# A change to a kernel

A Trainium2 kernel in raw Bass. Each change is traced through the code before it is run; then its result is given, and at the end why.

## The inputs

From the reference program:

~~~python
D_MODEL = 1024
BATCH = 1
SEQ = 256
DEPTH = 2
DEC_BATCH = 8
DEC_SEQ = 1
PAST_LEN = 256
PAGE_SIZE = 128
F32 = jnp.float32
EPS = 1e-6
POOL_WIDTH = D_MODEL // 4
POOL_GROUPS = 4
POOL_GROUP_WIDTH = POOL_WIDTH // POOL_GROUPS
POOL_WINDOWS = (2, 4, 8, 16)
POOL_PREV = max(POOL_WINDOWS) - 1
DIFF_HEADS = 4
DIFF_HEAD_DIM = D_MODEL // 16
DIFF_V_DIM = 2 * DIFF_HEAD_DIM
QK_WIDTH = DIFF_HEADS * 2 * DIFF_HEAD_DIM
ATTN_WIDTH = DIFF_HEADS * DIFF_V_DIM
Q_BLOCK = 128
SSM_WIDTH = D_MODEL // 4
SSM_GROUP_CH = 16
SSM_GROUPS = SSM_WIDTH // SSM_GROUP_CH
SSM_STATE = 64
DT_MIN = 0.001
DT_MAX = 0.1
IN_WIDTH = POOL_WIDTH + 2 * QK_WIDTH + ATTN_WIDTH + SSM_WIDTH
MIX_WIDTH = POOL_WIDTH + ATTN_WIDTH + SSM_WIDTH
NUM_BUCKETS = 32
MAX_EXACT = NUM_BUCKETS // 2
MAX_DISTANCE = 128
N_EXPERTS = 64
TOP_K = 8
N_EXPERT_GROUPS = 8
TOPK_GROUPS = 4
D_EXPERT = D_MODEL // 4
D_SHARED = D_EXPERT
ROUTED_SCALE = 2.5
kernel_name = 'hybrid_pool_diffattn_s5_moe_step'
~~~

The reference program's inputs, by name, type and shape:

~~~text
x_prompt: float32 [1, 256, 1024]
x_sample: float32 [8, 1, 1024]
cache_k: float32 [21, 2, 128, 4, 128]
cache_v: float32 [21, 2, 128, 4, 128]
state_pool: float32 [8, 2, 15, 256]
state_ssm_re: float32 [8, 2, 16, 64]
state_ssm_im: float32 [8, 2, 16, 64]
page_table: int32 [8, 2]
c_prompt: float32 [1, 1024]
c_sample: float32 [8, 1024]
rel_bias: float32 [32, 4]
w_ada: float32 [2, 1024, 6144]
b_ada: float32 [2, 6144]
norm1_g: float32 [2, 1024]
norm2_g: float32 [2, 1024]
final_g: float32 [1024]
w_in: float32 [2, 1024, 2048]
w_out: float32 [2, 1024, 1024]
pool_w: float32 [2, 4, 64, 64]
pool_scale: float32 [2, 256]
lam_q1: float32 [2, 64]
lam_k1: float32 [2, 64]
lam_q2: float32 [2, 64]
lam_k2: float32 [2, 64]
subln_g: float32 [2, 128]
ssm_a_re: float32 [2, 16, 64]
ssm_a_im: float32 [2, 16, 64]
ssm_log_dt: float32 [2, 16]
ssm_b_re: float32 [2, 16, 64, 16]
ssm_b_im: float32 [2, 16, 64, 16]
ssm_c_re: float32 [2, 16, 16, 64]
ssm_c_im: float32 [2, 16, 16, 64]
ssm_d: float32 [2, 256]
glu_w: float32 [2, 256, 256]
glu_b: float32 [2, 256]
router_w: float32 [2, 1024, 64]
router_bias: float32 [2, 64]
exp_w_gate: float32 [2, 64, 1024, 256]
exp_w_up: float32 [2, 64, 1024, 256]
exp_w_down: float32 [2, 64, 256, 1024]
shared_w_gate: float32 [2, 1024, 256]
shared_w_up: float32 [2, 1024, 256]
shared_w_down: float32 [2, 256, 1024]
~~~

## The kernel

This version passes the check below. Parts that the changes do not touch are left out, as marked.

~~~python
import math
import numpy as np
import concourse.bass as bass
from concourse import mybir
F32 = mybir.dt.float32
I32 = mybir.dt.int32
U32 = mybir.dt.uint32
ACT = mybir.ActivationFunctionType
ALU = mybir.AluOpType
AX = mybir.AxisListType
P = 128
D = 1024
KD = D // P
DEPTH = 2
NP_ = 256
NS = 8
T = NP_ + NS
NC = 1 + NS
# ... lines 19 to 24 left out
PROJ = IN_W // P
# ... lines 26 to 29 left out
PAGES = PAST // PAGE
ROWS = NS * HEADS * 2
NE, TOPK, NG, TOPG = 64, 8, 8, 4
PG = NE // NG
assert TOPK == 8 and PG == 8
SCALE_R = 2.5
SEG = 2048
ADA_SEGS, IN_SEGS, OUT_SEGS = 6 * D // 256, IN_W // 256, D // 256
# ... lines 38 to 43 left out
WIDE_OUT = WIDE_IN + WIDE_ADA - ADA_RING
WIDE_SHARED = WIDE_OUT + 1
WIDE_FILLS = WIDE_SHARED + 1
NARROW_OUT = 2 * (ADA_RING - ADA_FIRST)
NARROW_SHARED = NARROW_OUT + OUT_SEGS - 1
NARROW_FILLS = NARROW_SHARED + 1
assert WIDE_FILLS % 2 == 0 and NARROW_FILLS % 2 == 0
B = 64
SPARE = T * TOPK // (B + 1)
BLOCKS = NE + SPARE
assert NE // 2 == SPARE == 32
SPARE_AT = [(9 * s + 2) % SPARE for s in range(SPARE)]
STEPS = [b for e in range(NE) for b in ([e, NE + SPARE_AT.index(e // 2)] if e % 2 == 1 else [e])]
assert sorted(STEPS) == list(range(BLOCKS))
NSTEP = len(STEPS)
NRAW, NDOWN, NX, NY = 5, 4, 8, 4
# ... lines 60 to 67 stand in the diff
SPARE_STEPS = [n for n in range(NSTEP) if STEPS[n] >= NE]
MAIN_DOWN = [[n for n in range(r, NSTEP, NDOWN) if STEPS[n] < NE] for r in range(NDOWN)]
TOP = 16384
PAD = 4096
assert BLOCKS * B < TOP and T * TOPK < PAD
NEG = -1e30
ROUND = 12582912.0
TWO_PI_A = 6.28125
TWO_PI_B = 2 * math.pi - 6.28125
R_BADA, R_N1, R_N2, R_PS, R_SD, R_GB, R_SUB, R_AR, R_AI = 0, 48, 56, 64, 66, 68, 70, 71, 79
R_ALL = R_AI + SC
BUCKET_COLS = NP_ + P + 1
K_ID = 0
K_INV = K_ID + P
K_T = K_INV + 2 * NP_
K_HALF = K_T + NP_
# ... lines 84 to 139 left out
class Signal:
    def __init__(self, sem, per_layer, first=0):
        self.sem, self.per_layer, self.first = sem, per_layer, first
    def by(self, layer, k):
        return layer * self.per_layer + self.first + k
    def parts(self):
        return [Signal(self.sem, self.per_layer, n) for n in range(self.per_layer)]
class Links:
    def __init__(self, eng, sem):
        self.eng, self.sem, self.made = eng, sem, 0
    def __call__(self, ins):
        self.wait(self.mark(ins))
    def mark(self, ins):
        self.made += 1
        ins.then_inc(self.sem, 1)
        return self.made
    def wait(self, link):
        self.eng.wait_ge(self.sem, link)
def program(nc, a, out):
# ... lines 159 to 166 left out
    def placed(name, of, first, shape, dt):
        return nc.alloc_sbuf_tensor_at(name, shape, dt, offset=places[of] + 4 * first)
    def sem(name):
        return keep(nc.semaphore(name))
    def sig(name, per_layer):
        return Signal(sem(name), per_layer)
    cst = sb("cst", [P, K_END])
    xT = sb("xT", [P, KD, T])
    hT = sb("hT", [P, KD, T])
    projT = sb("projT", [P, PROJ, T])
    mixT = sb("mixT", [P, KD, T])
    wide = sb("wide", [P, 2, 2, SEG])
    narrow = sb("narrow", [P, 2, SEG])
    vbuf = sb("vbuf", [P, 4, PAGES, 512])
    kbuf = sb("kbuf", [P, 2, PAGES, 512])
# ... lines 182 to 205 left out
    modT = sb("modT", [P, 48, NC])
    scA = sb("scA", [P, 2, KD, NC])
# ... lines 208 to 225 left out
    rstd = sb("rstd", [P, T])
# ... lines 227 to 231 left out
    ps = keep(nc.psum_tensor("ps", [P, 8, 512], F32))
    skew = nc.dram_tensor("skew", (HEADS * P * BUCKET_COLS,), F32, kind="Internal").ap()
    hrows = nc.dram_tensor("hrows", (T, D), F32, kind="Internal").ap()
    yrows_k = nc.dram_tensor("yrows_k", (T * TOPK, D), F32, kind="Internal").ap()
# ... lines 236 to 239 left out
    kspare = hT[:, :, :].rearrange("p k t -> p (k t)")[:, 0:2 * PAGES * 512].rearrange("p (j g n) -> p j g n", j=2, g=PAGES)
    kpages = [kbuf[:, 0], kbuf[:, 1], kspare[:, 0], kspare[:, 1]]
    vpages = [vbuf[:, 0], vbuf[:, 1], vbuf[:, 2], vbuf[:, 3], *kpages]
    xrows = projT[:, :, :].rearrange("p a b -> p (a b)")[:, 0:4 * D].rearrange("p (a b) -> p a b", a=4)
    skews = scratch[:, 0:HEADS * BUCKET_COLS].rearrange("p (h i) -> p h i", h=HEADS)
    modrow = scratch[:, 0:1024].rearrange("p (a b) -> p a b", a=2)
    modrow_late = placed("modrow_late", "cosT", 0, [P, 4, 512], F32)
# ... lines 247 to 264 left out
    pe64 = mixT[0:ROWS, 2:5, :].rearrange("p k t -> p (k t)")[:, 0:PAST + 1]
    comb = mixT[0:ROWS, 2:5, :].rearrange("p k t -> p (k t)")[:, 2 * T:2 * T + NS * HEADS]
    selb = oT[0:NS, :, :].rearrange("p a b -> p (a b)")[:, 0:NS * P].rearrange("p (b q) -> p b q", b=NS)
    relbs = placed("relbs", "mixT", HEADS * P, [32, NS, HEADS, 2], F32)
    relbw = mixT[0:32, :, :].rearrange("p a b -> p (a b)")[:, 0:HEADS * P].rearrange("p (h q) -> p h q", h=HEADS)
    span = 2 * (PREV + NP_)
    ue, win_a, win_b = (vflat[:, 2048 + n * span:2048 + (n + 1) * span].rearrange("p (c t) -> p c t", c=2) for n in range(3))
    pooled = mixT[:, 0:2, :]
# ... lines 273 to 277 left out
    pick_a = [scratch[:, ROW:ROW + TOPK * B].rearrange("p (k r) -> p k r", k=TOPK),
              *(placed(f"pick_a{n}", "oT", TOPK * B * n, [P, TOPK, B], F32) for n in range(2))]
    order = placed("order", "bbT", 0, [P, 3, NE], F32)
    spare_upto = placed("spare_upto", "bbT", 3 * NE, [P, NE], F32)[:, :]
    spare_e = placed("spare_e", "bbT", 4 * NE, [P, SPARE], F32)[:, :]
    rank8 = placed("rank8", "bbT", 4 * NE + SPARE, [P, 3, TOPK], F32)[:, :, :]
    kept = placed("kept", "rowsS", 0, [P, 3, NE], F32)[:, :, :]
    gate_of = placed("gate_of", "rowsS", 3 * NE, [P, TOPK, NE], F32)[:, :, :]
    spare_is = scratch[:, PICK:PICK + SPARE * NE].rearrange("p (o e) -> p o e", o=SPARE)
    silu, act, actT = (scratch[:, PICK + 256 * n:PICK + 256 * n + 256].rearrange("p (n f) -> p n f", n=2) for n in range(3))
    raw_at = [("vbuf", 0), ("kbuf", 0), ("wide", 0), ("projT", 0), ("wide", 2 * SEG)]
    raw = [placed(f"raw{n}", of, first, [P, 2, SEG], F32) for n, (of, first) in enumerate(raw_at)]
    down_at = [("narrow", 0), ("mixT", 0), ("narrow", SEG), ("hT", 0)]
    dn = [placed(f"dn{n}", of, first, [P, 2, D], F32) for n, (of, first) in enumerate(down_at)]
    xg = [placed(f"xg{n}", "cosT", 512 * n, [P, 512], F32) if n < 4 else
          placed(f"xg{n}", "scratch", PICK + 768 + 512 * (n - 4), [P, 512], F32) if n < 6 else
          placed(f"xg{n}", "rowsS", (TOPK + 3) * NE + 512 * (n - 6), [P, 512], F32) for n in range(NX)]
    xTs = [placed(f"xTs{n}", "oT", 512 * n, [P, KD, 2, 32], F32) for n in range(2)]
    ytok = [placed(f"ytok{n}", "rowsP", 512 * n, [P, 512], F32) for n in range(NY)]
    htok = placed("htok", "projT", 0, [P, 3, D], F32)
    idx_x = placed("idx_x", "decS", 0, [P, BLOCKS], U32)
    idx_y = placed("idx_y", "stS", 0, [P, BLOCKS], U32)
    idx_w = placed("idx_w", "prodm", 0, [P, SPARE], U32)
    gk = placed("gk", "prodm", SPARE, [P, 3, TOPK], F32)
    gsel = placed("gsel", "qk", 0, [NS * TOPK, NS], F32)
    gflat = placed("gflat", "qk", NS, [NS * TOPK, 1], F32)
    shared_p = rowsP[:, :, :].rearrange("p a b -> p (a b)").rearrange("p (c t) -> p c t", c=KD)
# ... lines 305 to 312 stand in the diff
    spares = cflat[:, 384:448]
    spare_row = cflat[:, 448:512]
    o8, b8, p8 = (cflat[:, 512 + 24 * n:536 + 24 * n].rearrange("p (t k) -> p t k", t=3) for n in range(3))
    idx_f = cflat[:, 592:592 + BLOCKS]
    spare_n, spare_m, when8 = (cflat[:, 1376 + 24 * n:1400 + 24 * n].rearrange("p (t k) -> p t k", t=3) for n in range(3))
    biased = cflat[:, 800:992].rearrange("p (t e) -> p t e", t=3)
    masked = cflat[:, 992:1184].rearrange("p (t e) -> p t e", t=3)
    pairs = cflat[:, 1184:1376].rearrange("p (t g e) -> p t g e", t=3, g=NG)
    pairs2 = cflat[:, 1376:1568].rearrange("p (t g e) -> p t g e", t=3, g=NG)
    g8 = cflat[:, 1568:1760].rearrange("p (t g e) -> p t g e", t=3, g=NG)
    start_loaded = sem("start_loaded")
    pages_loaded = sem("pages_loaded")
    start_ready = sem("start_ready")
    start_zeroed = sem("start_zeroed")
    start_copied_a = sem("start_copied_a")
    start_vector = sem("start_vector")
# ... lines 329 to 338 left out
    rows_copied, mag_in, crow_ready, lam_sums = sig("params_vector", 4).parts()
# ... lines 340 to 343 left out
    dt_ready, mag_ready, lam_exp = sig("params_scalar", 3).parts()
# ... lines 345 to 364 left out
    dec_turned, dec_weights, dec_o_turned, sam_made = sig("dec_tensor", 4).parts()
    dec_exp, dec_o_copied = sig("dec_scalar", 2).parts()
# ... lines 367 to 379 left out
    chosen_ready, sh_act, rows_ready, spare_ready, sh_added, gk_ready, gsel_ready, sam_added = \
        sig("route_vector", 8).parts()
# ... lines 382 to 391 left out
    gelu_ready, glu_gate = sig("ssm_scalar", 2).parts()
    pool_sample, st_ready, y_ready, ssm_mixed, dec_scored, dec_max, comb_ready, w32_ready, o_ready, o_root = \
        sig("mixer_vector", 10).parts()
    st_turned, glu_made = sig("ssm_tensor", 2).parts()
# ... lines 396 to 409 left out
    sh_silu = sig("sh_silu", 1)
    sh_down = sig("sh_down", KD)
    sh_copied = sig("sh_copied", KD)
    out_first_used = sig("out_first_used", 1)
    out_last_used = sig("out_last_used", 1)
    raw_loaded = [sig(f"raw_loaded{r}", 32 * len(MAIN_RAW[r])) for r in range(NRAW)]
    down_loaded = [sig(f"down_loaded{r}", 16 * len(MAIN_DOWN[r])) for r in range(NDOWN)]
    spare_raw = [sig(f"spare_raw{r}", 32 * SPARE // 2) for r in range(2)]
    spare_down = [sig(f"spare_down{r}", 16 * SPARE // 2) for r in range(2)]
    x_gathered = [sig(f"x_gathered{r}", 16 * NSTEP // NX) for r in range(NX)]
    y_scattered = [sig(f"y_scattered{r}", 16 * NSTEP // NY) for r in range(NY)]
    x_turned = sig("x_turned", NSTEP)
    gu_made = sig("gu_made", NSTEP)
    silu_ready = sig("silu_ready", NSTEP)
    act_ready = sig("act_ready", NSTEP)
    act_turned = sig("act_turned", NSTEP)
# ... lines 426 to 432 stand in the diff
    x_ready = sig("x_ready", 1)
    cache_stored = sem("cache_stored")
    stores = sem("stores")
    y_stored = sem("y_stored")
    N_STORE = 4 + 1 + 3 + NS + 2 + 2 * NS
    last = {k: sem("last_" + k) for k in ("turned", "copied")}
    vlink, alink, plink = sem("vector_link"), sem("scalar_link"), sem("pool_link")
    layer_stores = Signal(stores, 16 * N_STORE)
    def raw_at_step(layer, n):
        if STEPS[n] >= NE:
            o = SPARE_STEPS.index(n)
            return spare_raw[o % 2].sem, spare_raw[o % 2].by(layer, 32 * (o // 2 + 1))
        return raw_loaded[n % NRAW].sem, raw_loaded[n % NRAW].by(layer, 32 * (MAIN_RAW[n % NRAW].index(n) + 1))
    def down_at_step(layer, n):
        if STEPS[n] >= NE:
            o = SPARE_STEPS.index(n)
            return spare_down[o % 2].sem, spare_down[o % 2].by(layer, 16 * (o // 2 + 1))
        return down_loaded[n % NDOWN].sem, down_loaded[n % NDOWN].by(layer, 16 * (MAIN_DOWN[n % NDOWN].index(n) + 1))
# ... lines 451 to 455 left out
    def early_at(layer, q):
        return narrow if (layer, q) == (0, 2) else raw[EARLY_RAW[layer][q]]
# ... lines 458 to 465 left out
    def first_parameters(eng, layer, part=None):
        n0 = [0]
        def par(dst, src):
            n0[0] += 1
            if part is None or n0[0] - 1 in part:
# ... lines 471 to 483 left out
        assert n0[0] == N_FIRST, n0
    def mid_parameters(eng, layer, part=None):
        n0 = [0]
        def par(dst, src):
            n0[0] += 1
            if part is None or n0[0] - 1 in part:
# ... lines 490 to 498 left out
        assert n0[0] == N_MID, n0
    def late_parameters(eng, layer, part=None):
        n0 = [0]
        def par(dst, src):
            n0[0] += 1
            if part is None or n0[0] - 1 in part:
# ... lines 505 to 516 left out
        assert n0[0] == N_LATE, n0
    @block.sync
    def _(sp):
# ... lines 520 to 536 left out
        def wide_fill(layer, f):
            ada, win = a["w_ada"][layer], a["w_in"][layer]
            wait_wide(layer, f)
            for j in range(2):
                if f == 0:
                    sp.dma_start(seg(wide[:, 0, j]), columns(win, ORDER[2 * j] // 2)).then_inc(wide_loaded[0], 16)
                elif f < WIDE_IN:
                    first = ORDER[4 * f] * P
                    assert ORDER[4 * f:4 * f + 4] == list(range(ORDER[4 * f], ORDER[4 * f] + 4))
# ... lines 546 to 553 left out
        def narrow_ada(layer, q):
# ... lines 555 to 560 left out
            for j in range(2):
                sp.dma_start(half_block(narrow[:, j]), block_columns(a["w_ada"][layer], q, j)).then_inc(narrow_loaded[j], 16)
# ... lines 563 to 567 left out
        load(start_loaded, xrows[1:NC, 3, :], a["c_sample"])
# ... lines 569 to 572 left out
        for layer in range(DEPTH):
# ... lines 574 to 586 left out
            for f in range(OUT_SEGS - 1):
# ... lines 588 to 591 left out
                sp.dma_start(seg(narrow[:, f % 2]), columns(wout, f + 1)).then_inc(narrow_loaded[f % 2], 16)
# ... lines 593 to 613 left out
            def down(n):
# ... lines 615 to 623 left out
                else:
                    sp.wait_ge(down_made.sem, down_made.by(layer, n - NDOWN + 1))
                sp.dma_start(dn[n % NDOWN][:, :, :].rearrange("p j n -> p (j n)"),
                             a["exp_w_down"][layer, b].rearrange("(p j) n -> p (j n)", p=P))\
                    .then_inc(down_loaded[n % NDOWN].sem, 16)
            for n in range(NSTEP + 2):
                if n < NSTEP and STEPS[n] < NE:
                    gate_up(n)
                if n == 1:
                    sp.wait_ge(out_made.sem, out_made.by(layer, 2 * (OUT_SEGS - 1)))
                    sp.dma_start(narrow[:, 1].rearrange("p (k n) -> p k n", k=2),
                                 a["shared_w_down"][layer].rearrange("(k p) n -> p k n", p=P)).then_inc(narrow_loaded[1], 16)
                if n >= 2 and STEPS[n - 2] < NE:
                    down(n - 2)
                if n == PARAMS_STEP and layer + 1 < DEPTH:
                    sp.wait_ge(params_free, layer + 1)
                    sp.wait_ge(cache_stored, layer + 2)
                if n >= PARAMS_STEP and layer + 1 < DEPTH:
                    two = range(2 * (n - PARAMS_STEP), 2 * (n - PARAMS_STEP) + 2)
                    first_parameters(sp, layer + 1, two)
                    mid_parameters(sp, layer + 1, [m - N_FIRST for m in two])
                    late_parameters(sp, layer + 1, [m - N_FIRST - N_MID for m in two])
            ytok_k = yrows_k.rearrange("(t k) n -> t k n", k=TOPK)
            def scattered(upto):
# ... lines 648 to 667 stand in the diff
                    early_ada(layer + 1, q)
            parts(0)
            next_ada(0)
# ... lines 671 to 681 stand in the diff
            dst, n = (out["y_prompt"][0, P * t:P * t + P, :], P) if t < 2 else (out["y_sample"][:, 0, :], NS)
            sp.dma_start(dst, yrows[0:n, t, :]).then_inc(y_stored, 16)
        sp.wait_ge(y_stored, 48)
    @block.gpsimd
    def _(pool):
        gp = nc.gpsimd
        def load(sem_, dst, src):
            pool.dma_start(dst, src, allow_slow_non_contiguous=True).then_inc(sem_, 16)
        chain = Links(pool, plink)
        gp.memset(poolw[:, :, :], 0.0).then_inc(start_zeroed, 1)
        gp.memset(w32[:, :, :, :], 0.0)
        gp.memset(skews[:, :, PAST + 1:], NEG)
        chain(gp.memset(scr[:, :, :], 0.0))
        pool.wait_ge(start_copied_a, 4)
        load(skew_moved, skew.rearrange("(h p i) -> p h i", h=HEADS, p=P), skews)
        gp.memset(placed("rowsS_all", "rowsS", 0, [P, 14 * P], F32)[:, :], 0.0)
# ... lines 698 to 711 left out
        for layer in range(DEPTH):
# ... lines 713 to 724 left out
            chain(gp.tensor_copy(ue[:, :, PREV:], projT[:, C_POOL:C_POOL + 2, 0:NP_]))
# ... lines 726 to 776 left out
            assert 16 * st[0] == layer_stores.per_layer, st
# ... lines 778 to 786 left out
            def scatter(n):
                b = STEPS[n]
                pool.wait_ge(y_copied.sem, y_copied.by(layer, n + 1))
                pool.indirect_dma_start(yrows_k.rearrange("t (h d) -> (t h) d", h=2),
# ... lines 791 to 802 left out
            assert STEPS[2] >= NE
# ... lines 804 to 811 left out
            for n in range(NSTEP):
                if n + NX < NSTEP:
# ... lines 814 to 816 left out
                if m < NSTEP and STEPS[m] >= NE:
# ... lines 818 to 820 left out
                if n == 8:
                    pool.wait_ge(gk_ready.sem, gk_ready.by(layer, 1))
                    load(sgate_moved.sem, sgate, gk[0:NS, 2, :])
# ... lines 824 to 828 left out
                m = n - 1 + NDOWN
                if n >= 1 and m < NSTEP and STEPS[m] >= NE:
                    spare_weights("exp_w_down", dn[m % NDOWN][:, :, :].rearrange("p j n -> p (j n)"), m, spare_down)
            scatter(NSTEP - 1)
        pool.wait_ge(stores, DEPTH * layer_stores.per_layer)
    @block.tensor
    def _(pe):
# ... lines 836 to 854 left out
        for k in range(KD):
            turn(ps[:, 0, NC * k:NC * k + NC], xrows[0:NC, 3, P * k:P * k + P], NC)
# ... lines 857 to 859 left out
        def warm(bank, n):
            for _ in range(n):
                mm(ps[:, bank, 0:NP_], ones, cst[:, 0:NP_], start=True, stop=True, skip_group_check=True)
        def sum_square(bank, parts, layer, k, done):
            pe.wait_ge(parts.sem, parts.by(layer, k + 1))
            ins = mm(ps[:, bank, 0:T], ones, hT[:, k, :], start=k == 0, stop=k == KD - 1, skip_group_check=True)
            if k == KD - 1:
                ins.then_inc(done, 1)
        def sum_squares(bank, parts, layer, done):
            for k in range(KD):
                sum_square(bank, parts, layer, k, done)
        def ada(layer, q, bank):
# ... lines 872 to 874 left out
            elif q < ADA_RING:
                for j in range(2):
                    pe.wait_ge(*narrow_at(layer, 2 * (q - ADA_FIRST) + j))
                w = narrow
# ... lines 879 to 888 left out
        def ada_turn(layer, q, bank, first):
            pe.wait_ge(ada_copied.sem, ada_copied.by(layer, q + 1))
            rows_ = modrow_at(q)
            for j in range(4):
                ins = mm(ps[:, bank, first + NC * j:first + NC * j + NC], rows_[:, P * j:P * j + P], cst[:, K_SUM:K_SUM + NC],
                         start=True, stop=True)
            ins.then_inc(ada_turned.sem, 1)
        def ada_early(layer):
            for q in range(ADA_FIRST):
# ... lines 898 to 900 left out
                if q >= 1:
                    ada_turn(layer, q - 1, 2, 4 * NC * (q - 1))
                if (layer, q) == (0, 1):
                    turn_mid(0, 7)
            ada_turn(layer, ADA_FIRST - 1, 2, 4 * NC * (ADA_FIRST - 1))
# ... lines 906 to 922 left out
        for layer in range(DEPTH):
            def W(s, k=1):
                pe.wait_ge(s.sem, s.by(layer, k))
            warm(5, 7 if layer > 0 else 4)
            def drive(p):
                if p >= 1:
                    W(bu_used, p)
                for j in range(2):
                    c = 2 * p + j
                    rows_ = slice(32 * (c % 4), 32 * (c % 4) + 32)
                    u = projT[rows_, C_U + c // 4, :]
# ... lines 934 to 964 left out
            def turn_rows(c0, t, bank):
                for h in range(HEADS):
                    ins = turn(ps[:, bank, P * h:P * h + P], projT[:, c0 + h, P * t:P * t + P], P)
                ins.then_inc(rows_made.sem, 1)
            def turn_samples(c0, n, bank):
                for k in range(n):
                    ins = turn(ps[0:NS, bank, P * k:P * k + P], projT[:, c0 + k, NP_:T], P)
                ins.then_inc(rows_made.sem, 1)
            for i, c in enumerate(ORDER):
# ... lines 974 to 982 left out
                for k in range(KD):
                    if i == 0:
                        W(h_ready, 1 + k)
                    ins = mm(ps[:, i % 2, 0:T], w[:, k, first:first + P], hT[:, k, :],
# ... lines 987 to 1048 left out
            for c in range(2):
                ins = turn(ps[0:PREV, 0, P * c:P * c + P], projT[:, c, NP_ - PREV:NP_], P)
# ... lines 1051 to 1054 left out
            for b in range(NS):
                if b == 6:
                    W(st_copied)
                    warm(6, 2)
# ... lines 1059 to 1083 left out
            def scores(n):
# ... lines 1085 to 1088 left out
                for m in range(2):
                    rows_ = slice(HD * m, HD * m + HD)
                    ins = mm(ps[:, 2 - 2 * i + m, 0:keys], projT[rows_, C_Q + h, P * i:P * i + P],
                             projT[rows_, C_K + h, 0:keys], start=True, stop=True, skip_group_check=True)
# ... lines 1093 to 1116 left out
            def out_part(c, ks):
                s = c // 2
                w = (wide[:, WIDE_OUT % 2, 0] if s == 0 else narrow[:, (s - 1) % 2]).rearrange("p (k n) -> p k n", k=KD)
                for k in ks:
                    if c == 0 and k in out_order[4:]:
                        W(attn_mixed, k - 1)
                    ins = mm(ps[:, OUT_BANK[c % 4], 0:T], w[:, k, P * (c % 2):P * (c % 2) + P], mixT[:, k, :],
# ... lines 1124 to 1202 left out
            warm(7, 6)
            for k in range(KD):
                W(h_ready, KD + 1 + k)
                ins = mm(ps[0:NE, 5, 0:T], rw[:, k, :], hT[:, k, :], start=k == 0, stop=k == KD - 1)
# ... lines 1207 to 1209 left out
            for t in range(3):
                n = P if t < 2 else NS
                for g in range(2):
                    if 2 * t + g >= 2:
                        W(htok_copied, 2 * t + g - 1)
                    for k in range(4):
                        ins = turn(ps[0:n, (4, 7)[g], P * k:P * k + P], hT[:, 4 * g + k, P * t:P * t + n], P)
# ... lines 1217 to 1224 left out
            for f in range(4):
                w = wide[:, 1, f // 2].rearrange("p (k n) -> p k n", k=KD)
                for k in range(KD):
                    ins = mm(ps[:, f, 0:T], w[:, k, P * (f % 2):P * (f % 2) + P], hT[:, k, :], start=k == 0, stop=k == KD - 1)
# ... lines 1229 to 1250 left out
            w = narrow[:, 1].rearrange("p (k n) -> p k n", k=2)
# ... lines 1252 to 1267 left out
            def down(n):
# ... lines 1269 to 1274 left out
                for j in range(2):
                    for h in range(2):
                        ins = mm(ps[64 * h:64 * h + 64, 5 + n % 2, :], actT[:, n % 2, 64 * j:64 * j + 64],
                                 dn[n % NDOWN][:, j, 512 * h:512 * h + 512], start=j == 0, stop=j == 1,
                                 skip_group_check=True, tile_position=(0, 64 * h))
                ins.then_inc(down_made.sem, 1)
# ... lines 1281 to 1283 left out
            for n in range(NSTEP):
                gate_up(n)
                if n >= 1:
                    down(n - 1)
                turn_act(n)
                if n == PREP_STEP and layer + 1 < DEPTH:
                    turn_first(layer + 1)
                if n == PREP_STEP + 3 and layer + 1 < DEPTH:
                    turn_mid(layer + 1, 7)
                if n == PREP_STEP + 6 and layer + 1 < DEPTH:
                    turn_late(layer + 1)
            down(NSTEP - 1)
            if layer + 1 < DEPTH:
                ada_early(layer + 1)
                pe.wait_ge(mod_ready.sem, mod_ready.by(layer + 1, 1))
            W(ysam_loaded, 16)
            W(gsel_ready)
# ... lines 1301 to 1309 stand in the diff
            W(y_summed, 2)
            for c in range(KD):
                turn(ps[:, c, P:2 * P], ysum[1][:, P * c:P * c + P], P).then_inc(moe_turned.sem, 1)
                if c >= 3:
                    sum_square(0, squares_1, layer + 1, c - 3, sumsq.sem)
            for k in range(KD - 3, KD):
                sum_square(0, squares_1, layer + 1, k, sumsq.sem)
        pe.wait_ge(h_ready.sem, h_ready.by(DEPTH, KD))
        for t in range(3):
            n = P if t < 2 else NS
            for g in range(2):
                for k in range(4):
                    ins = turn(ps[0:n, 1 + 2 * t + g, P * k:P * k + P], hT[:, 4 * g + k, P * t:P * t + n], P)
            ins.then_inc(last["turned"], 1)
    @block.scalar
    def _(se):
        act_ = nc.scalar.activation
        chain = Links(se, alink)
# ... lines 1328 to 1330 left out
        act_(xrows[0:NC, 3, :], xrows[0:NC, 3, :], ACT.Silu).then_inc(start_silu, 1)
# ... lines 1332 to 1335 left out
        def square(parts, done, layer):
            for k in range(KD):
                se.wait_ge(parts.sem, parts.by(layer, k + 1))
                act_(hT[:, k, :], xT[:, k, :], ACT.Square).then_inc(done.sem, 1)
# ... lines 1340 to 1363 left out
        def root(bank):
            act_(rstd[:, :], ps[:, bank, 0:T], ACT.Sqrt, bias=epsilon, scale=1.0 / D).then_inc(sd_ready.sem, 1)
        def shift(layer, first, c0):
            for k in range(KD):
                se.wait_ge(h_scaled.sem, h_scaled.by(layer, first + k + 1))
                act_(hT[:, k, 0:NP_], hT[:, k, 0:NP_], ACT.Identity, bias=modT[:, c0 + k, 0:1]).then_inc(h_ready.sem, 1)
# ... lines 1370 to 1386 left out
        for layer in range(DEPTH):
            def W(s, k=1):
                se.wait_ge(s.sem, s.by(layer, k))
            def ada_columns(q, bank, first):
                W(ada_turned, q + 1)
                act_(modT[:, 4 * q:4 * q + 4, :], ps[:, bank, first:first + 4 * NC].rearrange("p (a b) -> p a b", b=NC),
# ... lines 1393 to 1404 left out
            for i, c in enumerate(ORDER):
                W(proj_made, i + 1)
                act_(projT[:, c, :], ps[:, i % 2, 0:T], ACT.Copy).then_inc(proj_copied.sem, 1)
# ... lines 1408 to 1423 left out
                elif i in (9, 10):
                    n = i - 9
                    W(pool_made, n + 1)
                    act_(mixT[:, n, :], ps[:, 7, 0:T], ACT.Copy, scale=pT[:, R_PS + n:R_PS + n + 1]).then_inc(pool_mixed.sem, 1)
# ... lines 1428 to 1505 left out
            for k in range(KD):
                W(out_added, k + 1)
                act_(hT[:, k, :], xT[:, k, :], ACT.Square).then_inc(squares_2.sem, 1)
# ... lines 1509 to 1523 left out
            for c in range(KD):
                W(sh_down, c + 1)
                bank = (4, 5, 7)[c % 3]
                act_(shared_p[:, c, :], ps[:, bank, 0:NP_], ACT.Copy, scale=modT[:, 40 + c, 0:1])
                act_(shared_s[:, c, :], ps[:, bank, NP_:T], ACT.Copy).then_inc(sh_copied.sem, 1)
            W(spare_ready)
            for n in range(NSTEP):
# ... lines 1531 to 1545 left out
        yrows = projT[:, :, :].rearrange("p a b -> p (a b)")[:, 0:3 * D].rearrange("p (a b) -> p a b", a=3)
# ... lines 1547 to 1552 left out
    def _(dve):
        v = nc.vector
        ts, tt, stt, cp = v.tensor_scalar, v.tensor_tensor, v.scalar_tensor_tensor, v.tensor_copy
        chain = Links(dve, vlink)
# ... lines 1557 to 1563 left out
        for k in range(KD):
            dve.wait_ge(start_ready, k + 1)
            cp(xT[:, k, :], ps[:, k % 4, 0:T]).then_inc(x_part.sem, 1)
# ... lines 1567 to 1569 left out
        cp(condT[:, :, 0:NC], ps[:, 0, 0:KD * NC].rearrange("p (a b) -> p a b", a=KD))
# ... lines 1571 to 1574 left out
        def norm_root(layer, k):
            dve.wait_ge(sd_ready.sem, sd_ready.by(layer, k))
            chain(v.reciprocal(rstd[:, :], rstd[:, :]))
        def norm_scale(A, B, done):
            if B is None:
                for k in range(KD):
                    stt(hT[:, k, :], xT[:, k, :], A[:, k:k + 1], rstd[:, :], ALU.mult, ALU.mult).then_inc(done, 1)
                return
            hs_ = hT[:, :, NP_:T]
            chain(tt(hs_, xT[:, :, NP_:T], rstd[:, NP_:T].unsqueeze(1).to_broadcast([P, KD, NS]), ALU.mult))
            chain(tt(hs_, hs_, A[:, :, 1:NC], ALU.mult))
            tt(hs_, hs_, B[:, :, 1:NC], ALU.add)
            for k in range(KD):
                stt(hT[:, k, 0:NP_], xT[:, k, 0:NP_], A[:, k, 0:1], rstd[:, 0:NP_], ALU.mult, ALU.mult).then_inc(done, 1)
        S = lambda n: sp_[:, n, :]
        def scale_of_norm(n, c, r):
            chain(ts(scA[:, n], modT[:, c:c + 8, :], 1.0, None, ALU.add))
            chain(tt(scA[:, n], scA[:, n], pT[:, r:r + 8].unsqueeze(2).to_broadcast([P, KD, NC]), ALU.mult))
# ... lines 1593 to 1610 left out
        def prepare_angle(layer):
# ... lines 1612 to 1616 left out
            chain(ts(S(6), S(3), 1.0 / (2 * math.pi), ROUND, ALU.mult, ALU.add))
            chain(ts(S(6), S(6), ROUND, None, ALU.subtract))
            chain(stt(S(4), S(6), -TWO_PI_A, S(3), ALU.mult, ALU.add))
            chain(stt(S(4), S(6), -TWO_PI_B, S(4), ALU.mult, ALU.add))
            ts(S(4), S(4), -3.1415925, 3.1415925, ALU.max, ALU.min).then_inc(angle_ready.sem, 1)
            dve.wait_ge(angle_ready.sem, angle_ready.by(layer, 1))
            ts(S(5), S(4), 1.0 / (2 * math.pi), None, ALU.mult)
            chain(ts(S(12), S(4), ROUND / 1024, ROUND / 1024, ALU.add, ALU.subtract))
            chain(tt(S(13), S(4), S(12), ALU.subtract))
        def prepare_bc(layer):
# ... lines 1627 to 1633 left out
            chain(ts(S(16), S(9), 1.0, None, ALU.subtract))
# ... lines 1635 to 1650 left out
            for r in range(2):
                for h in range(2):
                    ins = ts(bpad[:, r, :, h, :], bb[:, r], half[:, h:h + 1], None, ALU.mult)
# ... lines 1654 to 1667 left out
        def modulate(layer):
            dve.wait_ge(ada_turned.sem, ada_turned.by(layer, ADA_FIRST))
            tt(modT[:, 0:16, :], ps[:, 2, 0:16 * NC].rearrange("p (a b) -> p a b", b=NC),
               pT[:, R_BADA:R_BADA + 16].unsqueeze(2).to_broadcast([P, 16, NC]), ALU.add).then_inc(mod_ready.sem, 1)
            dve.wait_ge(mod_ready.sem, mod_ready.by(layer, 1))
            scale_of_norm(0, 8, R_N1)
        tcol = cst[:, K_T:K_T + NP_]
        def angles(layer, p):
# ... lines 1676 to 1678 left out
            for j in range(2):
                c = 2 * p + j
                ts(a0[:, j, :], tcol, sp_[:, 12, c:c + 1], None, ALU.mult)
                ins = ts(a1[:, j, :], tcol, sp_[:, 5, c:c + 1], ROUND, ALU.mult, ALU.add)
            chain(ins)
            chain(ts(a1, a1, ROUND, None, ALU.subtract))
            chain(stt(a0, a1, -TWO_PI_A, a0, ALU.mult, ALU.add))
            chain(stt(a0, a1, -TWO_PI_B, a0, ALU.mult, ALU.add))
            for j in range(2):
                c = 2 * p + j
                ins = stt(a0[:, j, :], tcol, sp_[:, 13, c:c + 1], a0[:, j, :], ALU.mult, ALU.add)
            chain(ins)
            ts(a0, a0, -3.1415925, 3.1415925, ALU.max, ALU.min).then_inc(angle_ready.sem, 1)
# ... lines 1692 to 1697 left out
        modulate(0)
        for layer in range(DEPTH):
            def W(s, k=1):
                dve.wait_ge(s.sem, s.by(layer, k))
            if layer > 0:
                norm_root(layer, 1)
            norm_scale(scA[:, 0], modT[:, 0:8, :], h_scaled.sem)
# ... lines 1705 to 1712 left out
            for r in range(2):
                for h in range(2):
                    src = ps[:, 6, 256 * r:256 * r + 256].rearrange("p (t k h c) -> p t k h c", t=2, k=4, h=2)[:, :, :, h, :]
                    dst = cT[:, r].rearrange("p t (k h c) -> p t k h c", k=4, h=2)[:, :, :, h, :]
                    for t in range(2):
                        ins = ts(dst[:, t], src[:, t], half[:, h:h + 1], -1.0 if r else 1.0, ALU.mult, ALU.mult)
# ... lines 1719 to 1753 left out
            def pool_samples():
                W(proj_copied, 4)
                for c in range(2):
                    ins = cp(ueS[:, c, :, PREV], projT[:, c, NP_:T])
# ... lines 1758 to 1762 left out
                for n, w in enumerate(WINDOWS):
                    rows_, c = slice(64 * (n % 2), 64 * (n % 2) + 64), n // 2
                    ins = ts(pooled[rows_, c, NP_:T], pooled[rows_, c, NP_:T], 1.0 / w, None, ALU.mult)
                chain(ins)
                tt(pooled[:, :, NP_:T], pooled[:, :, NP_:T], projT[:, 0:2, NP_:T], ALU.subtract).then_inc(pool_sample.sem, 1)
# ... lines 1768 to 1780 left out
            for c in range(2):
                ins = stt(yv[:, c, :], projT[:, C_U + c, :], pT[:, R_SD + c:R_SD + c + 1], ps[:, 4 + c, 0:T], ALU.mult, ALU.add)
            ins.then_inc(y_ready.sem, 1)
            W(proj_copied, PROJ)
            def biased_scores(n):
# ... lines 1786 to 1791 left out
                stt(s, ps[:, 2 - 2 * i:4 - 2 * i, 0:keys], -(HD ** -0.5),
# ... lines 1793 to 1796 left out
            def weights(n):
# ... lines 1798 to 1804 left out
                chain(ts(sbuf_w0[:, 0:keys], p_[:, 1, 0:keys], rs[:, 1:2], neglam, ALU.mult, ALU.mult))
                stt(sbuf_w[:, n % 2, 0:keys], p_[:, 0, 0:keys], rs[:, 0:1], sbuf_w0[:, 0:keys], ALU.mult, ALU.add)\
                    .then_inc(w_ready.sem, 1)
            qs = projT[:, C_Q:C_Q + HEADS, NP_:T].rearrange("p h b -> p b h")
            ks = projT[:, C_K:C_K + HEADS, NP_:T].rearrange("p h b -> p b h")
            chain(tt(qk[:, :, :], qs, ks, ALU.mult))
            for m in range(2):
                ts(prodm[:, :, :, m], qk[:, :, :], half[:, m:m + 1], None, ALU.mult)
            for b in range(NS):
# ... lines 1814 to 1824 left out
                if b == 3:
                    W(glu_gate)
                    tt(mixT[:, 6:8, :], zv, gv, ALU.mult).then_inc(ssm_mixed.sem, 1)
            W(dec_turned)
            chain(stt(pe64[:, :], ps[0:ROWS, 6, 0:PAST + 1], HD ** -0.5, biasS[:, :], ALU.mult, ALU.add))
            chain(v.reduce_max(sm[0:ROWS, 8:9], pe64[:, :], AX.X))
            ts(sm[0:ROWS, 9:10], sm[0:ROWS, 8:9], -1.0, None, ALU.mult).then_inc(dec_max.sem, 1)
# ... lines 1832 to 1834 left out
            chain(stt(sm[0:ROWS, 8:9], cst[0:ROWS, K_M1:K_M1 + 1], sm[0:ROWS, 6:7], cst[0:ROWS, K_M0:K_M0 + 1], ALU.mult, ALU.add))
            ts(aps[:, :], cst[0:ROWS, K_AB:K_AB + NS], pe64[:, PAST:PAST + 1], None, ALU.mult)
            ts(comb[:, :], cst[0:ROWS, K_CMB:K_CMB + 32], sm[0:ROWS, 8:9], sm[0:ROWS, 11:12], ALU.mult, ALU.mult)\
# ... lines 1838 to 1855 left out
            tt(modT[:, 16:40, :], modT[:, 16:40, :],
               pT[:, R_BADA + 16:R_BADA + 40].unsqueeze(2).to_broadcast([P, 24, NC]), ALU.add).then_inc(mod_ready.sem, 1)
# ... lines 1858 to 1863 left out
            for h in range(HEADS):
                W(o_spread, h + 1)
                stt(mixT[:, 2 + h, :], ps[:, SPREAD_BANK[h], 0:T], sm[:, 7:8], oT[:, h, :], ALU.mult, ALU.mult)\
                    .then_inc(attn_mixed.sem, 1)
            for c in range(KD):
                W(out_made, c + 1)
                g = modT[:, 16 + c, :]
                tt(sm[:, 32 + 8 * (c % 2):40 + 8 * (c % 2)], ps[:, OUT_BANK[c % 4], NP_:T], g[:, 1:NC], ALU.mult)
                chain(stt(xT[:, c, 0:NP_], ps[:, OUT_BANK[c % 4], 0:NP_], g[:, 0:1], xT[:, c, 0:NP_], ALU.mult, ALU.add))
                tt(xT[:, c, NP_:T], xT[:, c, NP_:T], sm[:, 32 + 8 * (c % 2):40 + 8 * (c % 2)], ALU.add).then_inc(out_added.sem, 1)
            W(out_added, KD)
            norm_root(layer, 2)
            norm_scale(scA[:, 1], modT[:, 24:32, :], h_scaled.sem)
# ... lines 1877 to 1879 left out
            def copy_y(n):
                W(down_made, n + 1)
# ... lines 1882 to 1888 left out
            tt(modT[:, 40:48, :], modT[:, 40:48, :],
               pT[:, R_BADA + 40:R_BADA + 48].unsqueeze(2).to_broadcast([P, 8, NC]), ALU.add).then_inc(mod_ready.sem, 1)
# ... lines 1891 to 1913 left out
            chain(ts(rank[:, :, :], rank[:, :, :], float(TOPG), NEG, ALU.is_ge, ALU.mult))
# ... lines 1915 to 1922 left out
            ts(chosen[:, 0:2, :], masked[:, 0:2, :], 2 * NEG, None, ALU.is_le)
            ts(chosen[0:NS, 2, :], masked[0:NS, 2, :], 2 * NEG, None, ALU.is_le).then_inc(chosen_ready.sem, 1)
# ... lines 1925 to 1930 left out
            chain(ts(spares, counts, float(B + 1), None, ALU.is_ge))
            for j in range(2, -(-T // B)):
                chain(stt(spares, counts, float(j * B + 1), spares, ALU.is_ge, ALU.add))
            chain(v.tensor_tensor_scan(spare_upto, ones[:, 0:NE], spares, 0.0, ALU.mult, ALU.add))
            chain(tt(spares, spare_upto, spares, ALU.subtract))
            chain(stt(spare_row, spares, float(B), cst[:, K_SPARE:K_SPARE + NE], ALU.mult, ALU.add))
            tt(order[:, :, :], cst[:, K_FIRST:K_FIRST + NE].unsqueeze(1).to_broadcast([P, 3, NE]), place, ALU.subtract)
            chain(stt(beyond[:, :, :], place, float(B), spare_row.unsqueeze(1).to_broadcast([P, 3, NE]), ALU.is_ge, ALU.mult))
# ... lines 1939 to 1943 left out
            chain(ts(o8, t8[:, :, :], -1.0, float(TOP), ALU.mult, ALU.add))
            chain(ts(b8, o8, 1.0 / B, -(B - 1) / (2 * B), ALU.mult, ALU.add))
            chain(ts(b8, b8, ROUND, ROUND, ALU.add, ALU.subtract))
            ts(spare_n, b8, 9.0 / SPARE, -(9.0 * NE - 2) / SPARE - (SPARE - 1) / (2 * SPARE), ALU.mult, ALU.add)
            ts(spare_m, b8, 17.0, -(18.0 * NE - 5.5), ALU.mult, ALU.add)
            chain(stt(p8, b8, -float(B), o8, ALU.mult, ALU.add))
            chain(ts(spare_n, spare_n, ROUND, ROUND, ALU.add, ALU.subtract))
            chain(stt(spare_m, spare_n, -2.0 * SPARE, spare_m, ALU.mult, ALU.add))
            chain(stt(when8, b8, float(NE), spare_m, ALU.is_ge, ALU.mult))
# ... lines 1953 to 1972 left out
            chain(ts(idx_f, table, 1.0 / TOPK, PAD / TOPK - 0.4375, ALU.mult, ALU.add))
            chain(ts(idx_f, idx_f, ROUND, ROUND, ALU.add, ALU.subtract))
            for q in range(4):
                ins = ts(idx_x[32 * q:32 * q + 32, :], idx_f[32 * (q // 2):32 * (q // 2) + 32, :], 2.0, float(q % 2), ALU.mult, ALU.add)
            ins.then_inc(rows_ready.sem, 1)
            ts(idx_y[:, :], table, 2.0, cst[:, K_Y:K_Y + 1], ALU.mult, ALU.add)
# ... lines 1979 to 1981 left out
            ts(idx_w[:, :], spare_e, float(P), cst[:, K_ROW + layer:K_ROW + layer + 1], ALU.mult, ALU.add)\
# ... lines 1983 to 1992 left out
            links = [None, None]
            def gates(t):
                if t < 0:
                    dve.wait_ge(cache_stored, layer + 2)
                    chain(ts(kept, order[:, :, :], 0.0, None, ALU.is_gt))
                    chain(tt(scr[:, :, :], scr[:, :, :], kept, ALU.mult))
                    chain(v.tensor_reduce(gsum[:, :], scr[:, :, :], AX.X, ALU.add))
                    chain(ts(gsum[:, :], gsum[:, :], 1e-30, None, ALU.max))
                    chain(v.reciprocal(gsum[:, :], gsum[:, :]))
                    for u in range(3):
                        ins = ts(scr[:, u, :], scr[:, u, :], gsum[:, u:u + 1], SCALE_R, ALU.mult, ALU.mult)
                    chain(ins)
                    return
                chain(tt(gate_of, order[:, t, :].unsqueeze(1).to_broadcast([P, TOPK, NE]),
                         t8[:, t, :].unsqueeze(2).to_broadcast([P, TOPK, NE]), ALU.is_equal))
                chain(tt(gate_of, gate_of, scr[:, t, :].unsqueeze(1).to_broadcast([P, TOPK, NE]), ALU.mult))
                chain(v.tensor_reduce(kept[:, 0, 0:TOPK], gate_of, AX.X, ALU.add))
                move = kept[:, 1, :].rearrange("p (a b) -> p a b", a=TOPK)
                chain(tt(move, cst[:, K_T:K_T + TOPK].unsqueeze(2).to_broadcast([P, TOPK, TOPK]),
                         rank8[:, t, :].unsqueeze(1).to_broadcast([P, TOPK, TOPK]), ALU.is_equal))
                chain(tt(move, move, kept[:, 0, 0:TOPK].unsqueeze(1).to_broadcast([P, TOPK, TOPK]), ALU.mult))
                ins = v.tensor_reduce(gk[:, t, :], move, AX.X, ALU.add)
                if t == 2:
# ... lines 2016 to 2034 stand in the diff
                activate(n)
                if n >= 1:
                    copy_y(n - 1)
                copy_actT(n)
                if n + 2 < NSTEP:
                    turn_x(n + 2)
                else:
                    sum_parts(n + 2 - NSTEP, 0)
                if n == 0:
                    W(sh_copied, KD)
                    tt(xT[:, :, 0:NP_], xT[:, :, 0:NP_], shared_p, ALU.add).then_inc(sh_added.sem, 1)
                    chain(tt(shared_s, shared_s, modT[:, 40:48, 1:NC], ALU.mult))
                    tt(xT[:, :, NP_:T], xT[:, :, NP_:T], shared_s, ALU.add)
                if 1 <= n <= 4:
                    gates(n - 2)
                if layer + 1 < DEPTH and n == PREP_STEP + 1:
                    prepare_first(layer + 1)
                elif layer + 1 < DEPTH and n == PREP_STEP + 3:
                    prepare_angle(layer + 1)
                elif layer + 1 < DEPTH and n == PREP_STEP + 5:
                    prepare_mid(layer + 1)
                elif layer + 1 < DEPTH and n == PREP_STEP + 7:
                    prepare_bc(layer + 1)
                elif layer + 1 < DEPTH and n == PREP_STEP + 8:
                    prepare_late(layer + 1)
                elif layer + 1 < DEPTH and n == PREP_STEP + 10:
                    prepare_lam(layer + 1)
# ... lines 2062 to 2077 stand in the diff
            W(x_part, 2 * KD)
            dve.sem_inc(x_ready.sem, 1)
        norm_root(DEPTH, 1)
        norm_scale(finalg, None, h_ready.sem)
    for cm in reversed(ctx_list):
        cm.__exit__(None, None, None)
OUTPUTS = [
    ("y_prompt", (1, NP_, D)), ("y_sample", (NS, 1, D)),
    ("k_prompt", (1, DEPTH, NP_, HEADS, 2 * HD)), ("v_prompt", (1, DEPTH, NP_, HEADS, VD)),
    ("pool_prompt", (1, DEPTH, PREV, POOL_W)),
    ("ssm_re_prompt", (1, DEPTH, SG, SN)), ("ssm_im_prompt", (1, DEPTH, SG, SN)),
    ("k_sample", (NS, DEPTH, 1, HEADS, 2 * HD)), ("v_sample", (NS, DEPTH, 1, HEADS, VD)),
    ("pool_sample", (NS, DEPTH, PREV, POOL_W)),
    ("ssm_re_sample", (NS, DEPTH, SG, SN)), ("ssm_im_sample", (NS, DEPTH, SG, SN)),
]
def kernel(**inputs):
# ... lines 2094 to 2104 left out
    return tuple(r.results[0][f"out_{name}"] for name, _ in OUTPUTS)
~~~

## The check

Each version is built for the chip and then run in the instruction-level simulator with its race detector on. The run must end, and the outputs must be finite and agree with the reference within bounds. A version can fail by a data race, a semaphore race, a deadlock, NaN or inf, wrong values, a read of memory that it has not written, or a refusal by the build. The simulator fills memory that was never written with NaN and refuses most reads of bytes that still belong to an earlier tile.

## Change 1, to the kernel above

~~~diff
--- before.py
+++ after.py
@@ -60,8 +60,8 @@
 STEP_OF_RAW = [max(range(r, NSTEP, NRAW)) for r in range(NRAW)]
 assert STEP_OF_RAW == [95, 91, 92, 93, 94]
 EARLY_RAW = [[1, 2, 3, 4], [2, 3, 4, 0]]
-PARTS_AFTER = [NSTEP - TOPK + 2 * g + 1 for g in range(TOPK // 2)]
-assert STEP_OF_RAW[1] <= PARTS_AFTER[0] + 2 and [n % NDOWN for n in range(NSTEP - NDOWN, NSTEP)] == list(range(NDOWN))
+ROWS_AFTER = [NSTEP - TOPK + k for k in range(TOPK)]
+assert STEP_OF_RAW[1] <= ROWS_AFTER[1] + 2 and [n % NDOWN for n in range(NSTEP - NDOWN, NSTEP)] == list(range(NDOWN))
 OUT_BANK, SPREAD_BANK = [5, 7, 0, 1], [2, 3, 4, 6]
 PARAMS_STEP, PREP_STEP = 16, 40
 MAIN_RAW = [[n for n in range(r, NSTEP, NRAW) if STEPS[n] < NE] for r in range(NRAW)]
@@ -305,8 +305,10 @@
     shared_s = i0t[:, 0]
     ysum = [placed(f"ysum{t}", "cosT", D * t, [P, D], F32) for t in range(2)]
     ysam = placed("ysam", "rowsP", 0, [NS * TOPK, D], F32)
-    ypart_at = [("kbuf", 0), ("kbuf", SEG), ("narrow", 0), ("mixT", 0), ("narrow", SEG), ("hT", 0), ("projT", 0), ("projT", SEG)]
-    ypart = [[placed(f"ypart{t}{g}", *ypart_at[2 * g + t], [P, 2, D], F32) for g in range(4)] for t in range(2)]
+    ypart_at = [("kbuf", 0), ("kbuf", SEG), ("narrow", 0), ("mixT", 0)]
+    ylate_at = [("narrow", SEG), ("hT", 0), ("projT", 0), ("projT", SEG)]
+    ypart = [[placed(f"ypart{t}{g}", *ypart_at[2 * g + t], [P, 2, D], F32) for g in range(2)] for t in range(2)]
+    ylate = [placed(f"ylate{k}", *ylate_at[k], [P, 2, D], F32) for k in range(4)]
     cflat = cosT[:, :, :].rearrange("p a b -> p (a b)")
     chosen = cflat[:, 0:192].rearrange("p (t e) -> p t e", t=3)
     beyond = cflat[:, 192:384].rearrange("p (t e) -> p t e", t=3)
@@ -426,7 +428,8 @@
     actT_ready = sig("actT_ready", NSTEP)
     down_made = sig("down_made", NSTEP)
     y_copied = sig("y_copied", NSTEP)
-    y_loaded = [[sig(f"y_loaded{g}_{t}", 16) for t in range(2)] for g in range(4)]
+    y_loaded = [[sig(f"y_loaded{g}_{t}", 16) for t in range(2)] for g in range(2)]
+    ylate_loaded = [sig(f"ylate_loaded{k}", 16) for k in range(4)]
     ysam_loaded = sig("ysam_loaded", 16)
     y_summed = sig("y_summed", 2)
     moe_turned = sig("moe_turned", KD)
@@ -648,20 +651,26 @@
                 for n in range(upto - NY + 1, upto + 1):
                     sp.wait_ge(*scattered_at(layer, n))
             def parts(g):
-                scattered(PARTS_AFTER[g])
+                scattered(ROWS_AFTER[2 * g + 1])
                 if g == 0:
                     sp.wait_ge(gu_made.sem, gu_made.by(layer, STEP_OF_RAW[1] + 1))
-                elif g == 1:
+                else:
                     sp.wait_ge(down_made.sem, down_made.by(layer, NSTEP - 2))
-                elif g == 2:
-                    sp.wait_ge(down_made.sem, down_made.by(layer, NSTEP))
+                for t in range(2):
+                    sp.dma_start(ypart[t][g][:, :, :],
+                                 ytok_k[P * t:P * t + P, 2 * g:2 * g + 2, :]).then_inc(y_loaded[g][t].sem, 16)
+            def rows_late(k):
+                scattered(ROWS_AFTER[4 + k])
+                if k < 2:
+                    sp.wait_ge(down_made.sem, down_made.by(layer, NSTEP - 1 + k))
                 else:
                     sp.wait_ge(gu_made.sem, gu_made.by(layer, STEP_OF_RAW[3] + 1))
                     if layer + 1 < DEPTH:
                         sp.wait_ge(ada_made.sem, ada_made.by(layer + 1, 2))
-                for t in range(2):
-                    sp.dma_start(ypart[t][g][:, :, :],
-                                 ytok_k[P * t:P * t + P, 2 * g:2 * g + 2, :]).then_inc(y_loaded[g][t].sem, 16)
+                if k == 3:
+                    sp.dma_start(ysam[:, :], yrows_k[TOPK * NP_:TOPK * T, :]).then_inc(ysam_loaded.sem, 16)
+                sp.dma_start(ylate[k][:, :, :], yrows_k.rearrange("(t k) n -> t k n", k=TOPK)[0:NP_, 4 + k, :]
+                             .rearrange("(t p) n -> p t n", p=P)).then_inc(ylate_loaded[k].sem, 16)
             def next_ada(q):
                 if layer + 1 < DEPTH:
                     sp.wait_ge(gu_made.sem, gu_made.by(layer, STEP_OF_RAW[EARLY_RAW[layer + 1][q]] + 1))
@@ -671,11 +680,11 @@
             next_ada(1)
             parts(1)
             next_ada(2)
+            rows_late(0)
             next_ada(3)
-            parts(2)
-            scattered(NSTEP - 1)
-            sp.dma_start(ysam[:, :], yrows_k[TOPK * NP_:TOPK * T, :]).then_inc(ysam_loaded.sem, 16)
-            parts(3)
+            rows_late(1)
+            rows_late(2)
+            rows_late(3)
         yrows = projT[:, :, :].rearrange("p a b -> p (a b)")[:, 0:3 * D].rearrange("p (a b) -> p a b", a=3)
         for t in range(3):
             sp.wait_ge(last["copied"], 2 * t + 2)
@@ -1301,9 +1310,8 @@
             for c in range(KD):
                 ins = mm(ps[:, c, NP_:T], ysam[:, P * c:P * c + P], gsel[:, :], start=True, stop=True, skip_group_check=True)
             ins.then_inc(sam_made.sem, 1)
-            W(sam_added)
-            W(y_loaded[3][0], 16)
-            warm(7, 6)
+            W(ylate_loaded[2], 16)
+            warm(7, 4)
             W(y_summed, 1)
             for c in range(KD):
                 turn(ps[:, c, 0:P], ysum[0][:, P * c:P * c + P], P)
@@ -2016,19 +2024,21 @@
                     ins.then_inc(gk_ready.sem, 1)
                 else:
                     chain(ins)
+            def add_part(t, k, part):
+                gate = gk[:, t, k:k + 1]
+                if k == 0:
+                    link = ts(ysum[t][:, :], part, gate, None, ALU.mult)
+                else:
+                    chain.wait(links[t])
+                    link = stt(ysum[t][:, :], part, gate, ysum[t][:, :], ALU.mult, ALU.add)
+                if k < TOPK - 1:
+                    links[t] = chain.mark(link)
+                else:
+                    link.then_inc(y_summed.sem, 1)
             def sum_parts(t, g):
                 W(y_loaded[g][t], 16)
                 for k in (2 * g, 2 * g + 1):
-                    part, gate = ypart[t][g][:, k % 2, :], gk[:, t, k:k + 1]
-                    if k == 0:
-                        link = ts(ysum[t][:, :], part, gate, None, ALU.mult)
-                    else:
-                        chain.wait(links[t])
-                        link = stt(ysum[t][:, :], part, gate, ysum[t][:, :], ALU.mult, ALU.add)
-                    if k < TOPK - 1:
-                        links[t] = chain.mark(link)
-                    else:
-                        link.then_inc(y_summed.sem, 1)
+                    add_part(t, k, ypart[t][g][:, k % 2, :])
             for n in range(2):
                 turn_x(n)
             for n in range(NSTEP):
@@ -2062,16 +2072,18 @@
             copy_y(NSTEP - 1)
             W(sgate_moved, 32)
             ts(gsel[:, :], cst[0:NS * TOPK, K_AB:K_AB + NS], gflat[:, :], None, ALU.mult).then_inc(gsel_ready.sem, 1)
-            for g in range(1, TOPK // 2):
+            for t in range(2):
+                sum_parts(t, 1)
+            for k in range(4):
+                W(ylate_loaded[k], 16)
                 for t in range(2):
-                    sum_parts(t, g)
-                if g == 2:
-                    if layer + 1 < DEPTH:
-                        modulate(layer + 1)
-                    W(sam_made)
-                    tmp = rstd[:, 0:KD * NS].rearrange("p (c b) -> p c b", c=KD)
-                    chain(tt(tmp, ps[:, :, NP_:T], modT[:, 40:48, 1:NC], ALU.mult))
-                    tt(xT[:, :, NP_:T], xT[:, :, NP_:T], tmp, ALU.add).then_inc(sam_added.sem, 1)
+                    add_part(t, 4 + k, ylate[k][:, t, :])
+                if k == 1 and layer + 1 < DEPTH:
+                    modulate(layer + 1)
+            W(sam_made)
+            tmp = rstd[:, 0:KD * NS].rearrange("p (c b) -> p c b", c=KD)
+            chain(tt(tmp, ps[:, :, NP_:T], modT[:, 40:48, 1:NC], ALU.mult))
+            tt(xT[:, :, NP_:T], xT[:, :, NP_:T], tmp, ALU.add).then_inc(sam_added.sem, 1)
             for c in range(KD):
                 W(moe_turned, c + 1)
                 stt(xT[:, c, 0:NP_], ps[:, c, 0:NP_], modT[:, 40 + c, 0:1], xT[:, c, 0:NP_], ALU.mult, ALU.add).then_inc(x_part.sem, 1)
~~~

### Trace

1. The diff, hunk by hunk.
 - Constants: `PARTS_AFTER` (4 values) becomes `ROWS_AFTER` (8 values), and the assert is reworded.
 - Buffers: `ypart` shrinks to g = 0, 1 (kbuf, narrow 0, mixT). `ylate` takes narrow SEG, hT, projT 0 and projT SEG, one buffer per k = 4..7, holding both token tiles.
 - Semaphores: two `y_loaded` pairs and four `ylate_loaded`.
 - SP: `parts(g)` handles g = 0, 1. `rows_late(k)` is new, with the ysam load inside k = 3, and the call sequence changes.
 - PE: `W(sam_added)` and `W(y_loaded[3][0], 16)` go; `W(ylate_loaded[2], 16)` and `warm(7, 4)` come.
 - DVE: `add_part` is factored out. The tail sums g = 1 and then k = 4..7. The read of `ps[:, :, NP_:T]` moves behind every sum.

2. Constants. NSTEP = 64 + 32 = 96, so ROWS_AFTER = 88..95. Old PARTS_AFTER was 89, 91, 93, 95. ROWS_AFTER[1] = 89 and ROWS_AFTER[3] = 91, so `parts(0)` and `parts(1)` keep their bounds. If a token's 8 rows are ranked by step, all on different steps, row k is scattered by step 95 − (7 − k) = 88 + k. The rank computation is in left-out lines, but `rank8` and the old bound 88 + 2g + 1 agree with this. `rows_late(k)` loads row 4 + k after `scattered(92 + k)`, which matches. The assert reads 91 <= 91 and holds.

3. Are the `ylate` slots free when loaded? Each is 2*1024 = 2048 floats = SEG.
 - narrow SEG is dn[2], last used at step 94. `rows_late(0)` waits for down_made 95, which covers steps 0..94.
 - hT is dn[3], last used at step 95. `rows_late(1)` waits for 96.
 - projT 0..4095 is raw3, last used at step 93, and `STEP_OF_RAW[3] + 1` = 94 covers it. In layer 0, EARLY_RAW[1] = [2, 3, 4, 0] puts q = 1 in raw3, and the wait for ada_made 2 covers q = 0, 1.
 - mixT is dn[1], last used at step 93. `parts(1)` waits for down_made 94.
All five are covered.

4. DMA shape and source. `yrows_k` viewed as (t k) n, sliced [0:256, 4 + k, :], rearranged to p t n with t = 2, gives [128, 2, 1024], equal to `ylate[k]`. The SBUF side has its partition in dim 0 and the last dim is contiguous. `add_part(t, 4 + k, ylate[k][:, t, :])` reads tile t against gate `gk[:, t, 4 + k]`, so values correspond. Each `ylate_loaded[k]` gets one 16 per layer, and the wait is for the full 16.

5. ysam: rowsP also holds `ytok`. The load follows `scattered(95)` inside `rows_late(3)`, which waits on steps 92..95, one per ring. The last scatters have therefore finished reading ytok.

6. Could the order deadlock? SP: parts(0), next_ada(0), next_ada(1), parts(1), next_ada(2), rows_late(0), next_ada(3), rows_late(1), (2), (3). rows_late(0) needs scatter 92 and down 94, neither of which follows an ada on PE, since `down(NSTEP - 1)` precedes `ada_early`. rows_late(1) needs down 95 and scatter 93. DVE reaches `modulate(layer + 1)` after ylate_loaded[1]; PE waits for its mod_ready before `W(ysam_loaded, 16)`. rows_late(2) needs ada_made 2, produced before that mod_ready wait. DVE then needs ylate 2 and 3, and neither needs DVE beyond copy_y(95), already issued. `W(sam_made)` on DVE comes after y_summed reached 2, and PE gives sam_made before waiting on y_summed. No cycle appears in the printed lines.

7. Links: `links[t]` is marked after k = 0..6, and k = 7 increments y_summed once per tile. The order is t = 0, then t = 1, so y_summed 1 means ysum[0] complete and 2 means ysum[1] complete. In-place accumulation waits on its own link each time. That is sound.

8. The removed PE wait. `W(sam_added)` stood before `warm(7, 6)` and all turns. What did it order? DVE reads `ps[:, :, NP_:T]`, all eight banks at columns 256..263, in `chain(tt(tmp, ps[:, :, NP_:T], ...))`, and sam_added is incremented after that. PE afterwards writes every bank. Is there another edge from the DVE read to these PE writes?
 PE now runs: sample matmuls, sam_made, wait ylate_loaded[2], warm on bank 7, wait y_summed 1, `turn(ps[:, c, 0:P], ysum[0]...)` for banks 0..7, wait y_summed 2, `turn(ps[:, c, P:2 * P], ysum[1]...)` for banks 0..7.
 DVE now runs: k = 7 tile 0 (y_summed 1), k = 7 tile 1 (y_summed 2), W(sam_made), and only then the read of all banks.
 Every semaphore PE waits on up to the start of the `ysum[1]` turns (ylate_loaded[2], y_summed 1 and 2) is posted before the DVE read in DVE order or comes from a DMA. None of these is posted by the read or after it.

9. Timing. When tile 1's k = 7 posts y_summed 2, DVE proceeds to the `tt` over banks 0..7, and PE, released by the same increment, starts turning ysum[1] into banks 0, 1, 2 and on, with ysum[0]'s turns possibly still running. Columns 0..127 and 128..255 are disjoint from 256..263, so no bytes overlap. The Trainium skill's PSUM page says that a TensorE write and a VectorE read in one bank and 32-partition quadrant at the same time raise PSUM_COLLISION even at disjoint columns, and that the guard must be by bank. Both accesses span all 128 partitions, so every quadrant is shared. The warm matmuls in bank 7 are equally unordered with the read.

10. Does a later line close it? `W(moe_turned, c + 1)` orders the later `stt` reads after the turns, but stands behind the `tt` on DVE. It makes nothing on PE wait. `sum_square(0, ...)` at c = 3 follows squares that follow x_part, posted after the read, so the write to `ps[:, 0, 0:T]` with its byte overlap is ordered; the turns are not. The suspicion stays open, and it is met in layer 0 already.

11. Other removed edges. The xT sample columns are written by the `tt` incrementing sam_added, and scalar squares wait on x_part from later DVE instructions. Completion of the strict FIFO vector queue carries that, as in `norm_scale`. Narrow and projT reuse by SP in the next layer has its waits in left-out lines, which cannot be judged.

12. Weighing. Buffers, counts, row bounds and the wait order hold. The one fault is the lost ordering between DVE's eight-bank sample read and PE's transposes and warm matmuls. It exists on every schedule as a missing edge and the accesses are close in time. The forecast is a data race reported as a PSUM bank conflict, before any value comparison.

Verdict before the run: it fails with a data race (chance of passing: 6 in 100).

### Result

The version failed with a data race.

~~~text
PsumBankConflict: PSUM bank conflict (core 0): DVE READ(ps) and the earlier PE WRITE(ps) both use PSUM bank 7, partitions 0-31, and nothing orders them: the earlier instruction is PE instruction #2802 and engine DVE is only synchronized with PE instructions through #2798.
Prior Instruction I-7386 :  PE Matmult out=[dt.float32@ps_set+3584:[[4096, 128], [1, 256]]] in=[dt.float32@cst_set:[[1708, 128], [1, 256]], dt.float32@cst_set+1265:[[1708, 128], [1, 128]]] start_tensor_calc=True stop_tensor_calc=True tile_size=(128, 128) tile_position=(0, 0) 
Current Instruction I-14196 : DVE TensorTensor wait:S[dec_tensor]>=4 out=[dt.float32@rstd_set:[[264, 128], [1, 64]]] in=[dt.float32@ps_set+256:[[4096, 128], [512, 8], [1, 8]], dt.float32@modT_set+361:[[432, 128], [9, 8], [1, 8]]] op=AluOpType.mult  update:S[vector_link]++1
~~~

## Trying a fix

Steps 8 and 9 found this: PE #2802 is a `warm(7, 4)` matmul writing bank 7, and the DVE `tt` into `tmp` knows PE only through #2798. A repair must hold PE back until `sam_added`; waiting before `warm` covers it and all turns.

~~~diff
--- before.py
+++ after.py
@@ -1311,4 +1311,5 @@
                 ins = mm(ps[:, c, NP_:T], ysam[:, P * c:P * c + P], gsel[:, :], start=True, stop=True, skip_group_check=True)
             ins.then_inc(sam_made.sem, 1)
+            W(sam_added)
             W(ylate_loaded[2], 16)
             warm(7, 4)
~~~

`sam_added` comes after the chained `tt` read of all banks, so the warm matmuls and both sets of turns now follow it. Through `moe_turned` it also orders the sample columns of `xT` before `x_part`. DVE needs only `sam_made` there, which PE posts before the new wait, so no cycle arises. The remaining risk is a second fault in the late row loads or in left-out reuse waits; the printed buffers and bounds hold. Chance of passing: 88 in 100.

The patched version passed the check.

The run confirms that `W(sam_added)` before `warm(7, 4)` orders the warm matmuls and all turns behind the sample read; the patched version was not run on a chip. The patch cures the fault. The try's "must" is too strict: instead of `sam_added`, any signal that the sample read or a later DVE instruction posts would serve, provided that PE waits on it before the warm matmuls and that it does not itself depend on what PE does after that wait. The patch gives up the overlap of the `ysum[0]` turns with the last sum of tile 1, and makes `W(ylate_loaded[2], 16)` redundant. With the wait kept, moving the sample block ahead of the k = 7 sums would regain that overlap.

## Why change 1 failed

The passing kernel was protected by `W(sam_added)` ahead of `warm(7, 6)`. In the change, nothing that PE waits on before warming is posted by the DVE read or after it.

The rule comes from the message and the Trainium skill's PSUM page: guard by bank × quadrant, not by address. That page has the chip raise `PSUM_COLLISION` and corrupt reads when such accesses overlap in time. The `ysum[1]` turns follow `y_summed` 2 just as DVE goes on to its read, so a chip can be harmed (not run).

The trace in hindsight. Steps 8 and 9 decided it: the removed `W(sam_added)` was the edge between DVE's eight-bank read and PE's later writes. Step 9 put the turns first and called the warm matmuls "equally unordered"; the message names a warm matmul.

Recounted: ROWS_AFTER 88 to 95, the last expert steps that use the `ylate` slots (94, 95 and 93), and 2048 floats per slot all hold; in layer 0 the early ada weights use the projT slots after step 93, and the wait for `ada_made` 2 covers them. Step 10's "the turns are not" is too broad: by its own chain, the `sum_square` after the `ysum[1]` turn at c = 3 holds PE until after the read, so the `ysum[1]` turns into banks 4 to 7, which PE issues later, are ordered. The warm matmuls, all `ysum[0]` turns and the `ysum[1]` turns into banks 0 to 3 are not.

Step 2's rank reading rests partly on left-out lines. Step 11 left next-layer reuse open and leaned on FIFO completion, more than the skill's words say for VectorE. The patched version passing supports the rank reading and the reuse only in the simulator. It does not test the FIFO reliance for the sample columns of `xT`, because there `W(sam_added)` on PE and then `W(moe_turned, c + 1)` on DVE order the `xT` write before `x_part`.

To carry over. When a wait ahead of PE filler or transposes is removed or swapped for an earlier signal, list every other engine's PSUM read or write that the old wait placed before PE's later writes, find what still orders each one, and compare by bank and quadrant rather than by column.
